# A change to a kernel

A Trainium2 kernel in Tile. Each change is traced through the code before it is run; then its result is given, and at the end why.

## The inputs

From the reference program:

~~~python
D_MODEL = 2048
BATCH = 1
SEQ = 256
DEPTH = 1
DIFF_HEADS = 8
DIFF_D = 64
NSA_HEADS = 8
NSA_KV = 2
NSA_GROUP = NSA_HEADS // NSA_KV
NSA_DK = 128
NSA_DV = 128
CMP_LEN = 32
CMP_STRIDE = 16
CMP_HIDDEN = 256
SLC_LEN = 64
SLC_TOPK = 16
WINDOW = 512
N_BUCKETS = 32
MAX_DISTANCE = 128
D_FF = 5632
CONV_W = 3
Q_BLOCK = 128
EPS = 1e-6
NEG = -1e30
FORCE = 1e30
TINY = 1e-30
DIFF_QK = DIFF_HEADS * 2 * DIFF_D
DIFF_V = DIFF_HEADS * 2 * DIFF_D
NSA_Q = NSA_HEADS * NSA_DK
NSA_K = NSA_KV * NSA_DK
NSA_V = NSA_KV * NSA_DV
N_GATES = NSA_HEADS * 3
SPLIT_SIZES = (DIFF_QK, DIFF_QK, DIFF_V, NSA_Q, NSA_K, NSA_V, NSA_K, NSA_V, NSA_K, NSA_V, N_GATES)
IN_COLS = 2 * DIFF_QK + DIFF_V + NSA_Q + 3 * (NSA_K + NSA_V) + N_GATES
MIX_WIDTH = DIFF_HEADS * 2 * DIFF_D + NSA_HEADS * NSA_DV
N_MIXERS = 2
N_A_LAYERS = (DEPTH + N_MIXERS - 1) // N_MIXERS
N_B_LAYERS = DEPTH // N_MIXERS
HGRN_EXPAND = 128
HGRN_HEADS = D_MODEL // HGRN_EXPAND
HGRN_KEY_DIM = HGRN_HEADS * HGRN_EXPAND
def setup_inputs(seed=0):
    out = dict(first_inputs(seed))
    for name, value in second_inputs(seed + 1).items():
        if name != "x":
            out[name + "_2"] = value
    return out
def setup_inputs(seed=0):
    import zlib
    import numpy as np
    out = dict(_drawn_inputs(seed))
    spreads = {}
    factors = {'lambda_q2': 51.384,
     'cmp_pos_k': 8.0,
     'conv_b': 5.499,
     'hgrn_gnorm_2': 16.437,
     'norm_pre_mix_2': 3.585,
     'norm_post_mix_2': 4.931,
     'norm_pre_ffn_2': 4.331,
     'norm_post_ffn_2': 23.139}
    for name, (base, spread) in spreads.items():
        noise = np.random.default_rng([zlib.crc32(name.encode()), seed]).standard_normal(out[name].shape)
        drawn = base * np.exp(spread * noise) if base else spread * noise
        out[name] = __import__('jax').numpy.asarray(drawn.astype(out[name].dtype))
    for name, factor in factors.items():
        out[name] = (out[name] * factor).astype(out[name].dtype)
    return out
~~~

## The kernel

This version passes the check below. Parts that the changes do not touch are left out, as marked.

~~~python
import math
from collections import deque
from contextlib import ExitStack
import numpy as np
import concourse.bass as bass
import concourse.tile as tile
from concourse import mybir
from concourse._compat import with_exitstack
F32 = mybir.dt.float32
F32R = mybir.dt.float32r
I32 = mybir.dt.int32
AF = mybir.ActivationFunctionType
ALU = mybir.AluOpType
AX = mybir.AxisListType
P = 128
T = 256
D = 2048
KB = D // P
DFF = 5632
FB = DFF // P
EPS = 1e-6
NEG = -1e30
# ... lines 23 to 29 stand in the diff
LOAD_AHEAD = 4
# ... lines 31 to 34 left out
    return bass.AP(tensor=a.tensor, offset=a.offset + off, ap=[list(a.ap[0])] + [list(d) for d in dims])
class Background:
    def __init__(self):
        self.tasks = deque()
        self.count = 0
    def add(self, gen):
        self.tasks.append(gen)
    def step(self):
        for _ in range(len(self.tasks)):
# ... lines 44 to 49 left out
    def tick(self):
        self.count += 1
        if self.count % TICK == 0:
            self.step()
    def flush(self):
        while self.tasks:
            self.step()
class Permits:
    def __init__(self, n):
        self.free = n
    def enter(self, n=1):
        while self.free < n:
            yield
        self.free -= n
    def leave(self, n=1):
        self.free += n
class Operand:
    def __init__(self, hi, lo, ready=False):
        self.hi, self.lo = hi, lo
        self.ready = set(range(FB)) if ready else set()
class Weights:
    def __init__(self, nc, units, ws, wh, wl):
        self.nc, self.units = nc, units
        self.ws, self.wh, self.wl = ws, wh, wl
        self.cur = self.loaded = self.done = 0
        self.raw, self.hi, self.lo = {}, {}, {}
    def load(self, i):
        ap, nkb, ncols, _ = self.units[i]
        t = self.ws.tile([P, UNIT], F32, name="ws")
# ... lines 79 to 83 left out
        _, nkb, ncols, split = self.units[i]
# ... lines 85 to 89 left out
        src = self.raw[i]
        self.nc.scalar.activation(h, src, AF.Copy)
        self.nc.vector.tensor_tensor(l, src, h, op=ALU.subtract)
        self.hi[i], self.lo[i] = h, l
# ... lines 94 to 103 left out
    def take(self):
        i = self.cur
        self.cur += 1
        self.ahead(i)
        raw = self.raw.pop(i)
        if self.units[i][3]:
            return self.hi.pop(i), self.lo.pop(i)
        return raw, None
@with_exitstack
def two_blocks(ctx: ExitStack, tc: tile.TileContext, a: dict, out: bass.AP, dbg=None):
    nc = tc.nc
    bg = Background()
    const = ctx.enter_context(tc.tile_pool(name="const", bufs=1))
    small = ctx.enter_context(tc.tile_pool(name="small", bufs=4))
    ws_p = ctx.enter_context(tc.tile_pool(name="ws", bufs=5))
# ... lines 119 to 152 stand in the diff
    def plan_f(arr, idx, nkb=KB, step=8):
        for k in range(0, nkb, step):
            n = min(step, nkb - k)
            units.append((arr[idx, :, k:k + n, :], n, P, True))
    def plan_wave(arr):
        for k in range(KB):
            units.append((arr[:, k, :], WAVE, P, True))
    def plan_cmp(arr):
# ... lines 161 to 173 stand in the diff
            HSEQ.append(("v", h // 4))
        HSEQ += [(h, 0), (h, 1), (h, 2)]
# ... lines 176 to 185 stand in the diff
    for i in range(8):
# ... lines 187 to 203 stand in the diff
    n = 0
    for h, j in HSEQ[WAVE:]:
        if h == "v":
            plan_v(a["hv"][j], 512)
        else:
            plan_f(a["hin"], n)
            n += 1
# ... lines 211 to 223 stand in the diff
            later(nc.gpsimd.dma_start, t, a[name], lag=lag)
        else:
            nc.gpsimd.dma_start(t, a[name])
        return t
    def later(fn, *args, lag=1):
        def gen():
            for _ in range(lag):
# ... lines 231 to 237 stand in the diff
    f2conv = load_const("f2conv", [P, 2 * FB, 3], lag=60)
    lbr = load_const("lbr", [P, 2, KB], lag=4)
    lb = const.tile([P, 2, KB], F32, name="lb")
    lb1 = const.tile([P, 2, KB], F32, name="lb1")
    def lower_bounds():
# ... lines 243 to 249 left out
        nc.vector.tensor_scalar(lb1, lb, -1.0, 1.0, op0=ALU.mult, op1=ALU.add)
    ones = const.tile([P, P], F32, name="ones")
# ... lines 252 to 258 stand in the diff
        nc.tensor.matmul(ps, l, rh, start=False, stop=last)
    def need(src, k):
# ... lines 261 to 276 stand in the diff
        for k in range(KB):
            if before:
                before(k)
            h, l = W.take()
            need(src, k)
            for b in range(WAVE):
                if k == 0 and b % 2 == 0:
                    pss += mm_ps((0, T), (T, 2 * T))
                ps = pss[b]
                sh, sl, last = src.hi[:, k, :], src.lo[:, k, :], k == KB - 1
                nc.tensor.matmul(ps, h[:, b, :], sh, start=k == 0 and b % 2 == 0, stop=False, skip_group_check=True)
                nc.tensor.matmul(ps, h[:, b, :], sl, start=False, stop=False, skip_group_check=True)
                nc.tensor.matmul(ps, l[:, b, :], sh, start=False, stop=last, skip_group_check=True)
# ... lines 290 to 312 stand in the diff
        nc.vector.tensor_scalar(ms, ps2, scale, EPS, op0=ALU.mult, op1=ALU.add)
        r = small.tile([P, 2], F32, name=name + "_r")
        nc.gpsimd.tensor_tensor(r, ms, half, op=ALU.pow)
        return r
    def diagonals(r):
        dg = small.tile([P, 2, P], F32, name="dg", bufs=2)
        nc.vector.tensor_scalar(dg[:, 0, :], ident, r[:, 0:1], None, op0=ALU.mult)
        nc.scalar.activation(dg[:, 1, :], ident, AF.Copy, scale=r[:, 1:2])
        return dg
    def spread(dg):
# ... lines 323 to 328 stand in the diff
        for t in range(2):
            nc.scalar.activation(on[:, t, :], po[:, t * P:(t + 1) * P], AF.Square, accum_out=ss[:, t:t + 1])
        yield
        rs = rsqrt_of(ss, 1.0 / P, "head")
# ... lines 333 to 340 stand in the diff
        yield
        return pt
# ... lines 343 to 442 stand in the diff
        mhl = Operand(ac.tile([P, KB, T], F32R, name="mh"), ac.tile([P, KB, T], F32R, name="ml"))
        V = ac.tile([P, 2, sum(VW)], F32, name="V")
        kT = ac.tile([P, 2, 2, T], F32, name="kT")
# ... lines 446 to 460 left out
        bias = ac.tile([P, 16, T], F32, name="bias", tag="bias")
# ... lines 462 to 465 left out
        cm = cp.enter_context(tc.tile_pool(name="cm", bufs=1))
# ... lines 467 to 474 left out
        def setup_small():
# ... lines 476 to 491 left out
            nc.vector.tensor_scalar(lam, lam, LAM_INIT, None, op0=ALU.add)
# ... lines 493 to 499 stand in the diff
        def evac_cmp(i, g, ps):
            evac(kcs[:, i, g, :], ps)
        def gather_blocks(i):
            yield
            yield
            for g in range(2):
                b = cm.tile([P, 32, NCMP], F32, name="blk")
                cols = slice(g * NCMP, (g + 1) * NCMP)
                nc.vector.tensor_tensor(b, view(kcs[:, i, g, :], 0, [[1, 32], [16, NCMP]]),
                                        pos[:, i, :, None].to_broadcast([P, 32, NCMP]), op=ALU.add)
                yield
                nc.scalar.activation(bh[i][:, :, cols], b, AF.Copy)
                yield
                nc.vector.tensor_tensor(bl[i][:, :, cols], b, bh[i][:, :, cols], op=ALU.subtract)
                yield
            gathered.add(i)
        gathered = set()
        for i in range(2):
            for g in range(2):
# ... lines 519 to 528 stand in the diff
            for t in range(2):
                nc.scalar.activation(V[:, t, o:o + VW[c]], pss[t], AF.Copy, scale=fr.r[:, t:t + 1])
# ... lines 531 to 535 left out
            have_v.add(c)
# ... lines 537 to 542 stand in the diff
            for l in range(32):
                if l % 4 == 0:
                    h, lo = W.take()
# ... lines 546 to 552 left out
        at = hp.enter_context(tc.tile_pool(name="at", bufs=2))
        q3 = hp.enter_context(tc.tile_pool(name="q3", bufs=3))
        state = set()
        def finish_cmp():
            yield
            hg = at.tile([2 * NCMP, 2, T], F32, name="hg", bufs=1)
            nc.scalar.activation(hg, hps[:2 * NCMP, :].rearrange("p (a b) -> p a b", a=2), AF.Gelu_apprx_tanh)
# ... lines 560 to 573 stand in the diff
            nc.vector.tensor_copy(kcc, ps[:, :n])
            yield
            for g in range(2):
                ps = bg_ps()
                for b in range(2):
# ... lines 579 to 584 stand in the diff
        VD = [24 + 256 + P * i for i in range(4)] + [24 + 256 + 512 + 256 + P * i for i in range(4)]
        def softmax_stats(n):
            return (small.tile([P, n], F32, name="mx"), small.tile([P, n], F32, name="ng"),
                    small.tile([P, n], F32, name="sm"), small.tile([P, n], F32, name="rc"))
# ... lines 589 to 594 left out
        def split_out(kb, src, gain=1.0):
# ... lines 596 to 601 left out
        def nsa_head(i, q):
            g = i // 4
            bh = bias[:, 8 + i, :]
# ... lines 605 to 610 stand in the diff
                nc.tensor.matmul(psB[:, s * P:(s + 1) * P], q[:, :P], kT[:, s, g, :P], start=True, stop=True)
# ... lines 612 to 620 left out
            for s in range(2):
# ... lines 622 to 627 stand in the diff
                nc.scalar.activation(c_[:, t, :], c_[:, t, :], AF.Exp, bias=ng[:, t:t + 1])
# ... lines 629 to 643 left out
            for s in range(2):
                for t, (lo, hi) in enumerate(((0, P), (P, 384))):
                    nc.vector.tensor_scalar(s_[:, s, lo:hi], s_[:, s, lo:hi], rg[:, 1 + s, t:t + 1], None,
# ... lines 647 to 652 stand in the diff
                    src = s_[:, s, (0, P, T)[j]:(0, P, T)[j] + P]
                    nc.tensor.transpose(ps[:, j * P:(j + 1) * P], src, ident)
                nc.tensor.transpose(ps[:, 384:], pc[:, s, :], ident)
                d = at.tile([P, 512], F32, name="pT", bufs=4)
                if s == 0:
                    nc.scalar.activation(d, ps, AF.Copy)
# ... lines 659 to 665 stand in the diff
                nc.tensor.matmul(po, V[:, 0, o:o + P], pT[s][:, :T], start=s == 0, stop=False)
                nc.tensor.matmul(po[:, P:], V[:, 1, o:o + P], pT[s][:, T:384], start=False, stop=False)
            for t in range(2):
                nc.tensor.matmul(po[:, t * P:(t + 1) * P], vcc[:, g, :], pT[t][:NCMP, 384:], start=False,
# ... lines 670 to 679 stand in the diff
                nc.tensor.matmul(pss[m][:, P:384], qk[r, 0, P:], qk[r, 1, :], start=True, stop=True)
                nc.tensor.matmul(pss[m][:, :P], qk[r, 0, :P], qk[r, 1, :P], start=True, stop=True)
            yield
            mx, ng, sm, rc = softmax_stats(4)
            s_ = at.tile([P, 2, 384], F32, name="s_", bufs=3)
            for m in range(2):
# ... lines 686 to 691 stand in the diff
                    j = 2 * m + t
                    nc.scalar.activation(s_[:, m, lo:hi], s_[:, m, lo:hi], AF.Exp, bias=ng[:, j:j + 1],
                                         accum_out=sm[:, j:j + 1])
# ... lines 695 to 697 left out
            for t, (lo, hi) in enumerate(((0, P), (P, 384))):
                nc.vector.tensor_scalar(s_[:, 1, lo:hi], s_[:, 1, lo:hi], rc[:, 2 + t:3 + t], None, op0=ALU.mult)
# ... lines 700 to 712 stand in the diff
            nc.tensor.matmul(po[:, P:T], aT[:, P:T], V[:, 0, v], start=True, stop=False)
            nc.tensor.matmul(po[:, P:T], aT[:, T:384], V[:, 1, v], start=False, stop=True)
# ... lines 715 to 720 stand in the diff
            evac(q, ps, P ** -0.5)
            bg.add(nsa_head(i, q))
# ... lines 723 to 726 left out
        for i in range(8):
            if i in (1, 4, 5):
                c = {1: 1, 4: 2, 5: 3}[i]
                later(evac_v, v_chunk(hhl, VW[c]), c)
            later(start_nsa, i, block(hhl))
# ... lines 732 to 742 stand in the diff
            z0 = 1 if centred else 2
            zs = [fc.tile([P, T + 2], F32, name=f"z{i}") for i in range(3)]
            for z in zs:
                nc.vector.memset(z[:, 0:z0], 0.0)
                if centred:
# ... lines 748 to 773 stand in the diff
                nc.scalar.activation(s, u, AF.Silu if centred else AF.Gelu_apprx_tanh)
                gated[i // 2] = s
# ... lines 776 to 782 stand in the diff
                nc.vector.tensor_mul(u, gated.pop(f), u)
                yield
                yield
                nc.scalar.activation(ahl.hi[:, f, :], u, AF.Copy)
                yield
# ... lines 788 to 812 stand in the diff
        gn = hc.tile([P, 1], F32, name="gn")
# ... lines 814 to 817 left out
        def gate_in(h, j, ps, lag=1):
# ... lines 819 to 838 left out
        def recur(h):
# ... lines 840 to 844 left out
            ks = ht.tile([P, T], F32, name="ks")
# ... lines 846 to 852 left out
            def keys(m):
# ... lines 854 to 867 stand in the diff
                    nc.tensor.matmul(ps[:, t * P:(t + 1) * P], kk[:, t * P:(t + 1) * P],
# ... lines 869 to 872 left out
# ... lines 873 to 878 stand in the diff
                tot = nt
                yield
# ... lines 881 to 894 stand in the diff
# ... lines 895 to 898 left out
            pt = yield from head_norm(po, ht)
            while 1 not in inputs[h]:
# ... lines 901 to 906 stand in the diff
            nc.vector.tensor_tensor(mhl.lo[:, h, :], u, mhl.hi[:, h, :], op=ALU.subtract)
            mhl.ready.add(h)
# ... lines 909 to 915 left out
        for n, (h, j) in enumerate(HSEQ):
# ... lines 917 to 932 stand in the diff
    nf = np.maximum(n, 1).astype(np.float32)
# ... lines 934 to 946 left out
def _layout(v):
    def blocks(w, nkb=KB):
        return w.reshape(nkb, P, -1, P).transpose(2, 1, 0, 3)
    def rows(w):
        return w.reshape(-1, P, w.shape[-1]).transpose(1, 0, 2)
# ... lines 952 to 963 stand in the diff
    o["win_va"] = cols[:, :, :VW[0]]
# ... lines 965 to 970 left out
# ... lines 971 to 988 stand in the diff
    seq += [(h, 3) for h in range(KB - 4, KB)]
    hin = np.concatenate([parts[j][:, h, :] for h, j in seq], 1)
# ... lines 991 to 1003 stand in the diff
    from concourse.bass_utils import run_bass_kernel_spmd
    arrays = _layout({k: np.asarray(v) for k, v in inputs.items()})
    arrays.update(_constants())
# ... lines 1007 to 1015 stand in the diff
~~~

## The check

Each version is built for the chip and then run in the instruction-level simulator with its race detector on. The run must end, and the outputs must be finite and agree with the reference within bounds. A version can fail by a data race, a semaphore race, a deadlock, NaN or inf, wrong values, a read of memory that it has not written, or a refusal by the build. The simulator fills memory that was never written with NaN and refuses most reads of bytes that still belong to an earlier tile. Tile gives a tile its slot at its first write; tiles of one tag take their slots in the order in which the code first writes them, while other ready work may be reordered; a deadlock over slots is found when the kernel is built. The race detector takes semaphore waits and drains, with what follows from them, as order. Queue order serves between TensorE's matmuls and transposes, except in the row-tile case below; on another engine it does not order a compute instruction's write after an earlier compute instruction's read, whatever the distance. It also counts as data races, when nothing orders them, two engines on one PSUM bank and 32-partition quadrant, reads included; two matmuls from different row tiles of one tiling mode into one bank and quadrant; and two Pool instructions in which different Q7 cores both read or both write the same 16 partitions, the cores being counted from each operand's start partition. A wait on an engine's compute instruction covers its earlier compute instructions. Most reads of SBUF or PSUM bytes last written under another tensor's name are refused, padding included.

## Change 1, to the kernel above

~~~diff
--- before.py
+++ after.py
@@ -23,7 +23,8 @@
 TINY = 1e-30
 LAM_INIT = 0.8 - 0.6 * math.exp(-0.3 * 0)
 NCMP = 15
-WAVE = 6
+WAVE = 8
+CH = 512
 UNIT = 1024
 VW = [408, 384, 384, 384]
 LEVELS = [1, 2, 4, 8, 16, 32, 64]
@@ -119,34 +120,37 @@
     wh_p = ctx.enter_context(tc.tile_pool(name="wh", bufs=3))
     wl_p = ctx.enter_context(tc.tile_pool(name="wl", bufs=3))
     act_p = ctx.enter_context(tc.tile_pool(name="acts", bufs=1))
-    ps_mm = ctx.enter_context(tc.tile_pool(name="ps_mm", bufs=3, space=bass.MemoryType.PSUM))
-    ps_bg = ctx.enter_context(tc.tile_pool(name="ps_bg", bufs=5, space=bass.MemoryType.PSUM))
+    ps_mm = ctx.enter_context(tc.tile_pool(name="ps_mm", bufs=4, space=bass.MemoryType.PSUM))
+    ps_bg = ctx.enter_context(tc.tile_pool(name="ps_bg", bufs=4, space=bass.MemoryType.PSUM))
     dram = ctx.enter_context(tc.tile_pool(name="dram", bufs=1, space=bass.MemoryType.DRAM))
     ctx.enter_context(tc.manual_schedule())
     mm_use = {}
-    mm_free = [3]
-    lent = [0]
+    mm_free = Permits(4)
+    banks = Permits(4)
+    lend = [0, False]
     def mm_ps(*cuts):
-        left = [len(cuts), mm_free]
-        if not mm_free[0] and lent[0]:
-            lent[0] -= 1
-            left[1] = None
-            t = bg_ps()
+        if not mm_free.free and lend[0] and banks.free:
+            t, owner = bg_ps(), banks
         else:
-            while not mm_free[0]:
+            while not mm_free.free:
                 assert bg.tasks
                 bg.step()
-            mm_free[0] -= 1
-            t = ps_mm.tile([P, 512], F32, name="mm")
+            t, owner = ps_mm.tile([P, 512], F32, name="mm"), mm_free
+        owner.free -= 1
+        if owner is banks:
+            lend[0] -= 1
         views = [t[:, a:b] for a, b in cuts]
+        left = [len(cuts), owner]
         for v in views:
             mm_use[id(v)] = (v, left)
         return views
     def evacuated(v):
         left = mm_use.pop(id(v))[1]
         left[0] -= 1
-        if left[1]:
-            left[1][0] += not left[0]
+        if not left[0]:
+            left[1].free += 1
+            if left[1] is banks and lend[1]:
+                lend[0] += 1
     def bg_ps():
         return ps_bg.tile([P, 512], F32, name="bg")
     units = []
@@ -161,13 +165,11 @@
         for l in range(0, 32, 4):
             units.append((arr[:, l:l + 4, :], 4, 2 * P, True))
     def plan_v(arr, width):
-        for k in range(0, KB, 2):
+        for k in range(0, arr.shape[1], 2):
             units.append((arr[:, k:k + 2, :], 2, width, True))
-    def plan_d(arr, idx):
-        k = 0
-        for n in (8, 8, 7, 7, 7, 7):
-            units.append((arr[idx, :, k:k + n, :], n, P, True))
-            k += n
+    def plan_t(arr):
+        for k in range(KB):
+            units.append((arr[:, k, :], 2, CH, True))
     HSEQ = []
     for h in range(KB):
         if h % 4 == 0:
@@ -176,10 +178,8 @@
         if h < KB - 4:
             HSEQ.append((h, 3))
     HSEQ += [(h, 3) for h in range(KB - 4, KB)]
-    HSEQ = HSEQ[1:8] + HSEQ[:1] + HSEQ[8:]
+    HSEQ = HSEQ[1:9] + HSEQ[:1] + HSEQ[9:]
     plan_wave(a["win_w"])
-    for i in range(2):
-        plan_f(a["win_f"], i)
     plan_v(a["win_va"], VW[0])
     plan_cmp(a["cw1k"])
     plan_cmp(a["cw1v"])
@@ -187,17 +187,17 @@
         if i in (1, 4, 5):
             plan_v(a["win_vb"][{1: 0, 4: 1, 5: 2}[i]], 384)
         for j in range(3):
-            plan_f(a["win_f"], 2 + 3 * i + j)
+            plan_f(a["win_f"], 3 * i + j)
     def plan_out(w, rest):
-        plan_wave(w)
-        for i in range(KB - WAVE):
-            plan_f(rest, i)
+        plan_t(w)
+        for c in range(2):
+            plan_v(rest[c], CH)
     def plan_ffn(w, up, down):
         plan_wave(w)
         for i in range(2 * FB - WAVE):
             plan_f(up, i)
-        for i in range(KB):
-            plan_d(down, i)
+        for c in range(4):
+            plan_v(down[c], CH)
     plan_out(a["wout_w"], a["wout"])
     plan_ffn(a["wup_w"], a["wup"], a["wdown"])
     plan_wave(a["hin_w"])
@@ -211,13 +211,14 @@
     plan_out(a["hout_w"], a["hout"])
     plan_ffn(a["f2in_w"], a["f2in"], a["f2out"])
     W = Weights(nc, units, ws_p, wh_p, wl_p)
-    x = act_p.tile([P, KB, T], F32, name="x")
-    def slot(s, name, dtype=F32R):
-        return act_p.tile([P, KB, T], dtype, name=name, tag=s)
+    x = act_p.tile([P, 2, D], F32, name="x")
+    def slot(s, name, shape=(P, KB, T), dtype=F32R):
+        return act_p.tile(list(shape), dtype, name=name, tag=s)
     W.load(0)
     W.loaded = 1
-    for k, n in ((0, 1), (1, 1), (2, 2), (4, 4), (8, 4), (12, 4)):
-        nc.scalar.dma_start(x[:, k:k + n, :], a["xT"][:, k:k + n, :])
+    xv = a["x"].rearrange("(t p) d -> p t d", t=2)
+    for o, n in ((0, 128), (128, 384), (512, 512), (1024, 1024)):
+        nc.scalar.dma_start(x[:, :, o:o + n], xv[:, :, o:o + n])
     def load_const(name, shape, dtype=F32, lag=0):
         t = const.tile(shape, dtype, name="c_" + name)
         if lag:
@@ -231,7 +232,7 @@
                 yield
             fn(*args)
         bg.add(gen())
-    gains = load_const("gains", [P, 8, KB])
+    gains = load_const("gains", [P, 4, KB])
     ident = load_const("ident", [P, P])
     convw = load_const("convw", [P, 2 * FB, 3], lag=60)
     convb = load_const("convb", [P, 2 * FB], lag=60)
@@ -252,7 +253,7 @@
     nc.vector.memset(ones, 1.0)
     half = const.tile([P, 2], F32, name="half")
     nc.vector.memset(half, -0.5)
-    G_PRE1, G_POST1, G_PREF1, G_POSTF1, G_PRE2, G_POST2, G_PREF2, G_POSTF2 = range(8)
+    G_PRE1, G_PREF1, G_PRE2, G_PREF2 = range(4)
     def mm3(ps, h, l, rh, rl, first, last):
         nc.tensor.matmul(ps, h, rh, start=first, stop=False)
         nc.tensor.matmul(ps, h, rl, start=False, stop=False)
@@ -261,16 +262,14 @@
         while k not in src.ready:
             assert bg.tasks
             bg.step()
-    def block(src, nkb=KB):
+    def block(src):
         ps, = mm_ps((0, T))
-        k = 0
-        for n in ([8, 8] if nkb == KB else [8, 8, 7, 7, 7, 7]):
-            h, l = W.take()
-            for j in range(n):
-                need(src, k)
-                mm3(ps, h[:, j, :], l[:, j, :], src.hi[:, k, :], src.lo[:, k, :], k == 0, k == nkb - 1)
-                k += 1
-                bg.tick()
+        for k in range(KB):
+            if k % 8 == 0:
+                h, l = W.take()
+            need(src, k)
+            mm3(ps, h[:, k % 8, :], l[:, k % 8, :], src.hi[:, k, :], src.lo[:, k, :], k == 0, k == KB - 1)
+            bg.tick()
         return ps
     def wave(src, before=None, after=None):
         pss = []
@@ -290,23 +289,33 @@
                 bg.tick()
                 if b == 2 and after:
                     after(k)
-        lent[0] = 2
+        lend[0] = 2
         return pss
-    def v_chunk(src, width):
+    def mm3_t(ps, src, k, t, h, l, first, last):
+        xh, xl = src.hi[:, k, t * P:(t + 1) * P], src.lo[:, k, t * P:(t + 1) * P]
+        nc.tensor.matmul(ps, xh, h, start=first, stop=False)
+        nc.tensor.matmul(ps, xh, l, start=False, stop=False)
+        nc.tensor.matmul(ps, xl, h, start=False, stop=last)
+        for _ in range(2):
+            bg.tick()
+    def v_chunk(src, width, nkb=KB):
         pss = [mm_ps((0, width))[0] for _ in range(2)]
-        for u in range(KB // 2):
+        for k in range(nkb):
+            if k % 2 == 0:
+                h, l = W.take()
+            need(src, k)
+            for t, ps in enumerate(pss):
+                mm3_t(ps, src, k, t, h[:, k % 2, :], l[:, k % 2, :], k == 0, k == nkb - 1)
+        return pss
+    def wave_t(src):
+        pss = [[mm_ps((0, CH))[0] for _ in range(2)] for _ in range(2)]
+        for k in range(KB):
             h, l = W.take()
-            for j in range(2):
-                k = 2 * u + j
-                for t, ps in enumerate(pss):
-                    xh = src.hi[:, k, t * P:(t + 1) * P]
-                    xl = src.lo[:, k, t * P:(t + 1) * P]
-                    nc.tensor.matmul(ps, xh, h[:, j, :], start=k == 0, stop=False)
-                    nc.tensor.matmul(ps, xh, l[:, j, :], start=False, stop=False)
-                    nc.tensor.matmul(ps, xl, h[:, j, :], start=False, stop=k == KB - 1)
-                bg.tick()
-                bg.tick()
-                bg.tick()
+            need(src, k)
+            for c in range(2):
+                for t in range(2):
+                    mm3_t(pss[c][t], src, k, t, h[:, c, :], l[:, c, :], k == 0, k == KB - 1)
+        lend[0] = 2
         return pss
     def rsqrt_of(ps2, scale, name):
         ms = small.tile([P, 2], F32, name=name + "_ms")
@@ -323,6 +332,10 @@
         ps = bg_ps()[:, :T]
         nc.tensor.matmul(ps, ones, dg.rearrange("p a b -> p (a b)"), start=True, stop=True)
         return ps
+    def total(ss, name):
+        s2 = small.tile([P, 2], F32, name=name)
+        nc.vector.tensor_reduce(s2, ss, axis=AX.X, op=ALU.add)
+        return s2
     def head_norm(po, pool):
         ss = small.tile([P, 2], F32, name="hss")
         on = pool.tile([P, 2, P], F32, name="on")
@@ -333,8 +346,10 @@
         yield
         for t in range(2):
             nc.scalar.activation(on[:, t, :], po[:, t * P:(t + 1) * P], AF.Copy, scale=rs[:, t:t + 1])
+        banks.leave()
         yield
         yield
+        yield from banks.enter()
         pt = bg_ps()[:, :T]
         for t in range(2):
             nc.tensor.transpose(pt[:, t * P:(t + 1) * P], on[:, t, :], ident)
@@ -343,100 +358,88 @@
     class Front:
         def __init__(self, g, h):
             self.g, self.h = g, h
-            self.ps = bg_ps()
-            self.sq = {}
+            self.ss = small.tile([P, 2, 4], F32, name="fss")
             self.R = self.r = None
         def make(self, k):
+            ps = bg_ps()[:, :T]
+            for t in range(2):
+                nc.tensor.transpose(ps[:, t * P:(t + 1) * P], x[:, t, k * P:(k + 1) * P], ident)
             gk = gains[:, self.g, k:k + 1]
-            nc.scalar.activation(self.h.hi[:, k, :], x[:, k, :], AF.Copy, scale=gk)
-            nc.vector.scalar_tensor_tensor(self.h.lo[:, k, :], x[:, k, :], gk, self.h.hi[:, k, :],
+            nc.scalar.activation(self.h.hi[:, k, :], ps, AF.Copy, scale=gk)
+            nc.vector.scalar_tensor_tensor(self.h.lo[:, k, :], ps, gk, self.h.hi[:, k, :],
                                            op0=ALU.mult, op1=ALU.subtract)
-            self.sq[k] = small.tile([P, T], F32, name="sq", bufs=3)
-            nc.scalar.activation(self.sq[k], x[:, k, :], AF.Square)
             self.h.ready.add(k)
-        def stat(self, k):
-            sq = self.sq.pop(k)
-            for t in range(2):
-                nc.tensor.matmul(self.ps[:, t:t + 1], sq[:, t * P:(t + 1) * P], ones[:, 0:1],
-                                 start=k == 0 and t == 0, stop=k == KB - 1, skip_group_check=True)
+        def squares(self, c):
+            for t in range(2):
+                sq = small.tile([P, CH], F32, name="sq", bufs=2)
+                nc.scalar.activation(sq, x[:, t, c * CH:(c + 1) * CH], AF.Square, accum_out=self.ss[:, t, c:c + 1])
         def factor(self):
-            self.r = rsqrt_of(self.ps[:, 0:2], 1.0 / D, "front")
+            self.r = rsqrt_of(total(self.ss, "fs"), 1.0 / D, "front")
             self.dg = diagonals(self.r)
         def finish(self):
             self.R = fr_p.tile([P, T], F32, name="R")
             nc.scalar.activation(self.R, spread(self.dg), AF.Copy)
     fr_p = ctx.enter_context(tc.tile_pool(name="fr", bufs=2))
     class Back:
-        def __init__(self, g, yg):
-            self.g, self.yg = g, yg
-            self.acc = fr_p.tile([P, T], F32, name="acc", bufs=1)
-        def evac(self, m, ps):
-            gm = gains[:, self.g, m:m + 1]
-            if m == 0:
-                nc.scalar.activation(self.acc, ps, AF.Square)
-                nc.scalar.activation(self.yg[:, m, :], ps, AF.Copy, scale=gm)
-                evacuated(ps)
-                return
-            sq = small.tile([P, T], F32, name="sq", bufs=3)
-            nc.scalar.activation(sq, ps, AF.Square)
-            nc.scalar.activation(self.yg[:, m, :], ps, AF.Copy, scale=gm)
+        def __init__(self, name, yg):
+            self.yg = yg
+            self.gb = slot("B", "gb", (P, D), F32)
+            g = a[name]
+            nc.gpsimd.dma_start(self.gb, bass.AP(tensor=g.tensor, offset=g.offset, ap=[[0, P], [1, D]]))
+            self.ss = small.tile([P, 2, 4], F32, name="bss")
+        def square(self, c, t, ps):
+            sq = small.tile([P, CH], F32, name="sq", bufs=2)
+            nc.scalar.activation(sq, ps, AF.Square, accum_out=self.ss[:, t, c:c + 1])
+        def gain(self, c, t, ps):
+            cols = slice(c * CH, (c + 1) * CH)
+            nc.vector.tensor_mul(self.yg[:, t, cols], ps, self.gb[:, cols])
             evacuated(ps)
-            if m < KB - 1:
-                nc.vector.tensor_add(self.acc, self.acc, sq)
-            else:
-                self.last = sq
-            if m == KB - 2:
-                later(self.partial, lag=2)
-        def sums(self, s, first):
-            for t in range(2):
-                nc.tensor.matmul(self.ps[:, t:t + 1], s[:, t * P:(t + 1) * P], ones[:, 0:1],
-                                 start=first and t == 0, stop=not first, skip_group_check=True)
-        def partial(self):
-            self.ps = bg_ps()
-            self.sums(self.acc, True)
-        def factor(self):
-            self.sums(self.last, False)
-            return spread(diagonals(rsqrt_of(self.ps[:, 0:2], 1.0 / D, "back")))
-        def residual(self, R, k, n):
-            y = self.yg[:, k:k + n, :]
-            nc.vector.tensor_tensor(y, y, R[:, None, :].to_broadcast([P, n, T]), op=ALU.mult)
-            nc.vector.tensor_add(x[:, k:k + n, :], x[:, k:k + n, :], y)
-    GROUPS = {0: 1, 1: 1, 2: 2, 4: 2, 6: 2, 8: 2, 10: 2, 12: 2, 14: 2}
-    def boundary(back, g, h):
-        R = back.factor() if back else None
+        def evac(self, c, pss):
+            for t, ps in enumerate(pss):
+                self.square(c, t, ps)
+                self.gain(c, t, ps)
+        def factor(self, pss):
+            for t, ps in enumerate(pss):
+                self.square(3, t, ps)
+            self.r = rsqrt_of(total(self.ss, "bs"), 1.0 / D, "back")
+        def residual(self, o, n):
+            for t in range(2):
+                xs = x[:, t, o:o + n]
+                nc.vector.scalar_tensor_tensor(xs, self.yg[:, t, o:o + n], self.r[:, t:t + 1], xs,
+                                               op0=ALU.mult, op1=ALU.add)
+    def boundary(back, pss, g, h):
         fr = Front(g, h)
-        made = [0]
-        def upto(k):
-            while made[0] <= min(k, KB - 1):
-                m = made[0]
-                if m in GROUPS and back:
-                    back.residual(R, m, GROUPS[m])
-                fr.make(m)
-                made[0] += 1
+        if back:
+            back.factor(pss)
+            for k in range(2):
+                back.residual(k * P, P)
+        for k in range(2):
+            if back:
+                back.gain(3, k, pss[k])
+            fr.make(k)
+        def before(k):
+            if back and k % 2 == 0 and k < KB - 2:
+                back.residual((k + 2) * P, 2 * P)
         def after(k):
-            if k == 0:
-                fr.stat(0)
-            if k < KB - 1:
-                fr.stat(k + 1)
+            if k < KB - 2:
+                fr.make(k + 2)
+            c = {2: 0, 6: 1, 10: 2, 13: 3}.get(k)
+            if c is not None:
+                fr.squares(c)
             if k == KB - 2:
                 fr.factor()
             if k == KB - 1:
                 fr.finish()
-        pss = wave(h, lambda k: upto(k + 2), after)
-        return fr, pss
-    def out_blocks(src, g, pool, tag):
-        pss = wave(src)
-        back = Back(g, pool.tile([P, KB, T], F32, name="yg", tag=tag))
-        for m, ps in enumerate(pss):
-            later(back.evac, m, ps)
-        for m in range(WAVE, KB):
-            ps = block(src)
-            if m < KB - 1:
-                later(back.evac, m, ps)
-            else:
-                bg.flush()
-                back.evac(m, ps)
-        return back
+        return fr, wave(h, before, after)
+    def out_chunks(src, name, pool, tag):
+        pss = wave_t(src)
+        back = Back(name, pool.tile([P, 2, D], F32, name="yg", tag=tag))
+        for c in range(2):
+            later(back.evac, c, pss[c])
+        later(back.evac, 2, v_chunk(src, CH))
+        pss = v_chunk(src, CH)
+        bg.flush()
+        return back, pss
     with ExitStack() as ph:
         ac = ph.enter_context(tc.tile_pool(name="ac", bufs=1))
         hhl = Operand(slot("A", "hh"), slot("B", "hl"))
@@ -493,7 +496,7 @@
             nc.vector.tensor_scalar(g08, subln, 1.0 - LAM_INIT, None, op0=ALU.mult)
             lower_bounds()
         later(setup_small, lag=24)
-        fr, pss = boundary(None, G_PRE1, hhl)
+        fr, pss = boundary(None, None, G_PRE1, hhl)
         def evac(dst, ps, scale=1.0):
             nc.vector.scalar_tensor_tensor(dst, ps, scale, fr.R, op0=ALU.mult, op1=ALU.mult)
             evacuated(ps)
@@ -519,10 +522,9 @@
                 later(evac_cmp, i, g, pss[2 * i + g])
         for g in range(2):
             later(evac, kT[:, 0, g, :], pss[4 + g])
-        bg.add(gather_blocks(0))
-        for g in range(2):
-            later(evac, kT[:, 1, g, :], block(hhl))
-        bg.add(gather_blocks(1))
+            later(evac, kT[:, 1, g, :], pss[6 + g])
+        for i in range(2):
+            bg.add(gather_blocks(i))
         have_v = set()
         def evac_v(pss, c):
             o = sum(VW[:c])
@@ -537,6 +539,7 @@
         later(evac_v, v_chunk(hhl, VW[0]), 0)
         while len(gathered) < 2:
             bg.step()
+        lend[0] = 0
         hps, = mm_ps((0, 512))
         for i in range(2):
             o = hps[:2 * NCMP, i * T:(i + 1) * T]
@@ -560,14 +563,17 @@
             evacuated(hps)
             yield
             yield
+            yield from banks.enter()
             ps = bg_ps()
             n = 2 * NCMP
             for i in range(4):
                 nc.tensor.transpose(ps[:, i * n:(i + 1) * n], hg[:, i // 2, (i % 2) * P:(i % 2 + 1) * P], ident[:n, :n])
             hT = at.tile([P, 2, 2, n], F32, name="hT", bufs=1)
             nc.scalar.activation(hT, ps[:, :4 * n].rearrange("p (a b c) -> p a b c", a=2, b=2), AF.Copy)
-            yield
-            yield
+            banks.leave()
+            yield
+            yield
+            yield from banks.enter()
             ps = bg_ps()
             for b in range(2):
                 nc.tensor.matmul(ps[:, :n], cw2[:, 0, b, :], hT[:, 0, b, :], start=b == 0, stop=b == 1)
@@ -579,6 +585,7 @@
                     nc.tensor.matmul(ps[:NCMP, :P], hT[:, 1, b, g * NCMP:(g + 1) * NCMP],
                                      cw2[:, 1, b, :], start=b == 0, stop=b == 1)
                 nc.vector.tensor_copy(vcc[:, g, :], ps[:NCMP, :P])
+            banks.leave()
             state.add("cmp")
         bg.add(finish_cmp())
         VS = {0: 24, 1: 24 + 256 + 512}
@@ -605,6 +612,7 @@
             while "cmp" not in state:
                 yield
             yield from heads.enter()
+            yield from banks.enter(2)
             psA, psB = bg_ps(), bg_ps()
             for s in range(2):
                 nc.tensor.matmul(psA[:, s * T:(s + 1) * T], q[:, P:], kT[:, s, g, :], start=True, stop=True)
@@ -622,6 +630,7 @@
                 score_max(s_[:, s, :P], psB[:, s * P:(s + 1) * P], bh[:, P:], mx[:, 2 + 2 * s:3 + 2 * s])
                 score_max(s_[:, s, P:], psA[:, s * T:(s + 1) * T], bh, mx[:, 3 + 2 * s:4 + 2 * s])
             nc.vector.tensor_scalar(ng, mx, -1.0, None, op0=ALU.mult)
+            banks.leave(2)
             yield
             pc = pcs[i % 2]
             for t in range(2):
@@ -647,6 +656,7 @@
                                             op0=ALU.mult)
             yield
             pT = []
+            yield from banks.enter(2)
             for s in range(2):
                 ps = bg_ps()
                 for j in range(3):
@@ -659,7 +669,9 @@
                 else:
                     nc.vector.tensor_copy(d, ps)
                 pT.append(d)
-            yield
+            banks.leave(2)
+            yield
+            yield from banks.enter()
             po = bg_ps()[:, :T]
             for s in range(2):
                 o = VS[g] + s * P
@@ -670,10 +682,12 @@
                                  stop=t == 1)
             yield
             yield from split_out(2 * i, po)
+            banks.leave()
             heads.leave()
         def diff_head(i, qk):
             bh = bias[:, i, :]
             yield from heads.enter()
+            yield from banks.enter(2)
             pss = [bg_ps() for _ in range(2)]
             for m in range(2):
                 r = slice(64 * m, 64 * m + 64)
@@ -686,6 +700,7 @@
                 score_max(s_[:, m, :P], pss[m][:, :P], bh[:, P:], mx[:, 2 * m:2 * m + 1])
                 score_max(s_[:, m, P:], pss[m][:, P:384], bh, mx[:, 2 * m + 1:2 * m + 2])
             nc.vector.tensor_scalar(ng, mx, -1.0, None, op0=ALU.mult)
+            banks.leave(2)
             yield
             for m in range(2):
                 for t, (lo, hi) in enumerate(((0, P), (P, 384))):
@@ -700,13 +715,16 @@
                 nc.vector.scalar_tensor_tensor(s_[:, 0, lo:hi], s_[:, 0, lo:hi], rc[:, t:t + 1], s_[:, 1, lo:hi],
                                                op0=ALU.mult, op1=ALU.add)
             yield
+            yield from banks.enter()
             ps = bg_ps()
             for j in range(3):
                 o = (0, P, T)[j]
                 nc.tensor.transpose(ps[:, j * P:(j + 1) * P], s_[:, 0, o:o + P], ident)
             aT = at.tile([P, 512], F32, name="pT", bufs=4)
             nc.scalar.activation(aT[:, :384], ps[:, :384], AF.Copy)
-            yield
+            banks.leave()
+            yield
+            yield from banks.enter()
             po = bg_ps()
             v = slice(VD[i], VD[i] + P)
             nc.tensor.matmul(po[:, :P], aT[:, :P], V[:, 0, v], start=True, stop=True)
@@ -715,6 +733,7 @@
             yield
             pt = yield from head_norm(po, at)
             yield from split_out(2 * i + 1, pt, g08)
+            banks.leave()
             heads.leave()
         def start_nsa(i, ps):
             q = q3.tile([P, T], F32, name="nq")
@@ -732,11 +751,11 @@
             qk = q3.tile([P, 2, T], F32, name="dqk")
             later(start_diff, i, block(hhl), qk, 0)
             later(start_diff, i, block(hhl), qk, 1)
-        back = out_blocks(mhl, G_POST1, ac, "bias")
+        back, pss = out_chunks(mhl, "g_post1", ac, "bias")
         hp.close()
         hhl = Operand(slot("A", "hh"), slot("B", "hl"))
-        fr, pss = boundary(back, G_PREF1, hhl)
-    def ffn(hhl, fr, pss, cw, cb, centred, gp):
+        fr, pss = boundary(back, pss, G_PREF1, hhl)
+    def ffn(hhl, fr, pss, cw, cb, centred, post):
         with ExitStack() as ph:
             fc = ph.enter_context(tc.tile_pool(name="fc", bufs=1))
             ft = ph.enter_context(tc.tile_pool(name="ft", bufs=4))
@@ -748,26 +767,29 @@
                     nc.vector.memset(z[:, T + 1:], 0.0)
             ahl = Operand(fc.tile([P, FB, T], F32R, name="ah"), fc.tile([P, FB, T], F32R, name="al"))
             gated = {}
+            lend[:] = 3, True
             def conv(i, ps):
-                z = zs[i % 3]
+                while not zs:
+                    yield
+                z = zs.pop()
                 nc.vector.tensor_tensor(z[:, z0:z0 + T], ps, fr.R, op=ALU.mult)
                 evacuated(ps)
+                yield
                 u = ft.tile([P, T], F32, name="u")
-                taps = [(0, 0), (1, 1), (2, 2)]
-                j, o = taps[2]
                 if cb is not None:
-                    nc.vector.tensor_scalar(u, z[:, o:o + T], cw[:, i, j:j + 1], cb[:, i:i + 1],
-                                            op0=ALU.mult, op1=ALU.add)
+                    nc.scalar.activation(u, z[:, 2:2 + T], AF.Identity, scale=cw[:, i, 2:3], bias=cb[:, i:i + 1])
                 else:
-                    nc.vector.tensor_scalar(u, z[:, o:o + T], cw[:, i, j:j + 1], None, op0=ALU.mult)
-                for j, o in taps[:2]:
-                    nc.vector.scalar_tensor_tensor(u, z[:, o:o + T], cw[:, i, j:j + 1], u,
+                    nc.scalar.activation(u, z[:, 2:2 + T], AF.Copy, scale=cw[:, i, 2:3])
+                yield
+                for j in range(2):
+                    nc.vector.scalar_tensor_tensor(u, z[:, j:j + T], cw[:, i, j:j + 1], u,
                                                    op0=ALU.mult, op1=ALU.add)
+                zs.append(z)
                 return u
             def gate_task(i, ps, lag=1):
                 for _ in range(lag):
                     yield
-                u = conv(i, ps)
+                u = yield from conv(i, ps)
                 yield
                 yield
                 s = ft.tile([P, T], F32, name="s", bufs=2)
@@ -776,7 +798,7 @@
             def up_task(i, ps, lag=1):
                 for _ in range(lag):
                     yield
-                u = conv(i, ps)
+                u = yield from conv(i, ps)
                 f = i // 2
                 while f not in gated:
                     yield
@@ -788,25 +810,23 @@
                 nc.vector.tensor_tensor(ahl.lo[:, f, :], u, ahl.hi[:, f, :], op=ALU.subtract)
                 ahl.ready.add(f)
             for i in range(WAVE):
-                bg.add((up_task if i % 2 else gate_task)(i, pss[i], 1 + i))
+                bg.add((up_task if i % 2 else gate_task)(i, pss[i], 1 + 6 * (i // 2) + i % 2))
             for i in range(WAVE, 2 * FB):
                 bg.add((up_task if i % 2 else gate_task)(i, block(hhl)))
-            back = Back(gp, slot("A", "yg", F32))
-            for m in range(KB):
-                ps = block(ahl, FB)
-                if m < KB - 1:
-                    later(back.evac, m, ps)
-                else:
-                    bg.flush()
-                    back.evac(m, ps)
-        return back
-    back = ffn(hhl, fr, pss, convw, convb, False, G_POSTF1)
+            back = Back(post, slot("A", "yg", (P, 2, D), F32))
+            for c in range(3):
+                later(back.evac, c, v_chunk(ahl, CH, FB))
+            pss = v_chunk(ahl, CH, FB)
+            bg.flush()
+            lend[:] = 0, False
+        return back, pss
+    back, pss = ffn(hhl, fr, pss, convw, convb, False, "g_postf1")
     with ExitStack() as ph:
         hc = ph.enter_context(tc.tile_pool(name="hc", bufs=1))
         hp = ExitStack()
         ht = hp.enter_context(tc.tile_pool(name="ht", bufs=3))
         hhl = Operand(slot("B", "hh"), hc.tile([P, KB, T], F32R, name="hl2", tag="hl2"))
-        fr, pss = boundary(back, G_PRE2, hhl)
+        fr, pss = boundary(back, pss, G_PRE2, hhl)
         mhl = Operand(slot("A", "mh"), hc.tile([P, KB, T], F32R, name="ml2"))
         masks = hc.tile([P, len(LEVELS), P], I32, name="masks")
         nc.gpsimd.dma_start(masks, a["masks"])
@@ -854,14 +874,17 @@
                 nc.scalar.activation(kk.rearrange("p (b s i) -> p b s i", s=2, i=m),
                                      view(lv, 0, [[2 * m, T // (2 * m)], [3 * T + m, 2], [1, m]]), AF.Copy)
             keys(1)
+            yield from banks.enter()
             ps = bg_ps()
             for t in range(2):
                 nc.tensor.matmul(ps[:, t * P:(t + 1) * P], ks[:, t * P:(t + 1) * P], q[:, t * P:(t + 1) * P],
                                  start=True, stop=True)
             yield
             nc.scalar.activation(Md, ps[:, :T].rearrange("p (t s) -> p t s", t=2), AF.Copy)
+            banks.leave()
             yield
             for n, m in enumerate(LEVELS):
+                yield from banks.enter()
                 ps = bg_ps()
                 nb = P // (2 * m)
                 for t in range(2):
@@ -873,6 +896,7 @@
                 yield
                 nc.vector.copy_predicated(Md, masks[:, n:n + 1, :].to_broadcast([P, 2, P]),
                                           ps[:, :T].rearrange("p (t s) -> p t s", t=2))
+                banks.leave()
                 up_v = view(lv, 0, [[2 * T + m, 2], [2 * m, 2 * nb2], [1, m]])
                 tv_f = tot.rearrange("p a b -> p (a b)")
                 nc.vector.tensor_tensor(up_v, up_v, view(tv_f, 1, [[-1, 2], [2, 2 * nb2], [0, m]]), op=ALU.mult)
@@ -881,14 +905,17 @@
                 if m < P // 2:
                     keys(2 * m)
                     yield
+            yield from banks.enter()
             ps = bg_ps()
             nc.tensor.matmul(ps[:, :P], lv[:, 0, :P], lv[:, 2, P:], start=True, stop=True)
             nc.tensor.matmul(ps[:, P:T], lv[:, 3, P:], lv[:, 1, :P], start=True, stop=True)
             yield
             nc.scalar.activation(view(M, P, [[1, T]]), ps[:, :T], AF.Copy)
+            banks.leave()
             while h // 4 not in have_v:
                 yield
             yield
+            yield from banks.enter()
             po = bg_ps()
             vt, vo = have_v[h // 4], (h % 4) * P
             for t in range(2):
@@ -901,6 +928,7 @@
                 yield
             u = ht.tile([P, T], F32, name="ou")
             nc.vector.scalar_tensor_tensor(u, pt, gn, sig[:, 1, :], op0=ALU.mult, op1=ALU.mult)
+            banks.leave()
             yield
             nc.scalar.activation(mhl.hi[:, h, :], u, AF.Copy)
             yield
@@ -917,16 +945,21 @@
             if h == "v":
                 later(evac_hv, v_chunk(hhl, 512), j)
             else:
-                bg.add(gate_in(h, j, pss[n] if n < WAVE else block(hhl), 1 + n // 2 if n < WAVE else 1))
-        back = out_blocks(mhl, G_POST2, hc, "hl2")
+                bg.add(gate_in(h, j, pss[n] if n < WAVE else block(hhl), 1 + n if n < WAVE else 1))
+        lend[0] = 0
+        back, pss = out_chunks(mhl, "g_post2", hc, "hl2")
         hp.close()
         hhl = Operand(slot("A", "hh"), slot("B", "hl"))
-        fr, pss = boundary(back, G_PREF2, hhl)
-    back = ffn(hhl, fr, pss, f2conv, None, True, G_POSTF2)
-    R = back.factor()
-    for k in range(0, KB, 4):
-        back.residual(R, k, 4)
-        nc.sync.dma_start(out[:, k:k + 4, :], x[:, k:k + 4, :])
+        fr, pss = boundary(back, pss, G_PREF2, hhl)
+    back, pss = ffn(hhl, fr, pss, f2conv, None, True, "g_postf2")
+    back.factor(pss)
+    for o in range(0, D, CH):
+        if o == CH:
+            for t in range(2):
+                back.gain(3, t, pss[t])
+        back.residual(o, CH)
+        for t in range(2):
+            (nc.sync if t else nc.scalar).dma_start(out[t * P:(t + 1) * P, o:o + CH], x[:, t, o:o + CH])
 def _constants():
     delta = 255 - np.arange(384)
     n = np.maximum(delta, 0)
@@ -952,12 +985,12 @@
     def feats(g):
         return g.reshape(-1, P).T
     o = {}
-    o["xT"] = rows(v["x"][0].T)
+    o["x"] = v["x"][0]
     w = v["w_in"][0]
     dq, dk, dv, nq, kc, vc, ks, vs, kw, vw, g = np.split(
         w, np.cumsum([1024, 1024, 1024, 1024, 256, 256, 256, 256, 256, 256]), axis=1)
-    fb = [kw] + [m[:, P * i:P * i + P] for i in range(8) for m in (nq, dq, dk)]
-    o["win_w"] = rows(np.concatenate([kc, vc, ks], 1))
+    fb = [m[:, P * i:P * i + P] for i in range(8) for m in (nq, dq, dk)]
+    o["win_w"] = rows(np.concatenate([kc, vc, ks, kw], 1))
     o["win_f"] = blocks(np.concatenate(fb, 1))
     cols = np.concatenate([g, vs[:, :P], vw[:, :P], dv[:, :512], vs[:, P:], vw[:, P:], dv[:, 512:]], 1)
     cols = rows(cols)
@@ -971,18 +1004,23 @@
     o["lq"] = np.stack([v["lambda_q1"][0], v["lambda_q2"][0], v["lambda_k1"][0], v["lambda_k2"][0]], 1)
     o["relb"] = v["rel_bias"]
     o["gains"] = np.stack([feats(v[n][0]) for n in (
-        "pre_mix_norm", "post_mix_norm", "pre_ffn_norm", "post_ffn_norm",
-        "norm_pre_mix_2", "norm_post_mix_2", "norm_pre_ffn_2", "norm_post_ffn_2")], 1)
+        "pre_mix_norm", "pre_ffn_norm", "norm_pre_mix_2", "norm_pre_ffn_2")], 1)
+    for n, name in (("g_post1", "post_mix_norm"), ("g_postf1", "post_ffn_norm"),
+                    ("g_post2", "norm_post_mix_2"), ("g_postf2", "norm_post_ffn_2")):
+        o[n] = v[name][0]
+    def chunks(w):
+        r = rows(w)
+        return r.reshape(P, r.shape[1], -1, CH).transpose(2, 0, 1, 3)
     wo = v["w_out"][0].reshape(2, 8, P, D)[::-1].transpose(1, 0, 2, 3).reshape(D, D)
     nw = WAVE * P
-    o["wout_w"], o["wout"] = rows(wo[:, :nw]), blocks(wo[:, nw:])
+    o["wout_w"], o["wout"] = rows(wo[:, :2 * CH]), chunks(wo[:, 2 * CH:])
     def paired(w):
         return np.stack([w[..., :DFF].reshape(-1, FB, P), w[..., DFF:].reshape(-1, FB, P)], 2)
     up = paired(v["w_up"][0]).reshape(D, 2 * DFF)
     o["wup_w"], o["wup"] = rows(up[:, :nw]), blocks(up[:, nw:])
     o["convw"] = paired(v["conv_w"][0]).reshape(3, 2 * FB, P).transpose(2, 1, 0)
     o["convb"] = paired(v["conv_b"]).reshape(2 * FB, P).T
-    o["wdown"] = blocks(v["w_down"][0], FB)
+    o["wdown"] = chunks(v["w_down"][0])
     w = v["hgrn_w_in_2"][0]
     parts = [w[:, D * j:D * j + D].reshape(D, KB, P) for j in (0, 1, 2, 4)]
     seq = [(h, j) for h in range(KB) for j in range(4) if h < KB - 4 or j < 3]
@@ -991,13 +1029,13 @@
     o["hin_w"], o["hin"] = rows(hin[:, :nw]), blocks(hin[:, nw:])
     o["hv"] = rows(w[:, 3 * D:4 * D]).reshape(P, KB, 4, 512).transpose(2, 0, 1, 3)
     wo = v["hgrn_w_out_2"][0]
-    o["hout_w"], o["hout"] = rows(wo[:, :nw]), blocks(wo[:, nw:])
+    o["hout_w"], o["hout"] = rows(wo[:, :2 * CH]), chunks(wo[:, 2 * CH:])
     o["lbr"] = v["hgrn_lower_bounds_2"].reshape(2, KB, P).transpose(2, 0, 1)
     o["gnorm"] = v["hgrn_gnorm_2"][0][:, None]
     up = paired(v["ffn_w_in_2"][0]).reshape(D, 2 * DFF)
     o["f2in_w"], o["f2in"] = rows(up[:, :nw]), blocks(up[:, nw:])
     o["f2conv"] = paired(v["ffn_w_conv_2"][0]).reshape(3, 2 * FB, P).transpose(2, 1, 0)
-    o["f2out"] = blocks(v["ffn_w_out_2"][0], FB)
+    o["f2out"] = chunks(v["ffn_w_out_2"][0])
     return {k: np.ascontiguousarray(x) for k, x in o.items()}
 def kernel(**inputs):
     import concourse.bacc as bacc
@@ -1007,9 +1045,8 @@
     nc = bacc.Bacc("TRN2", target_bir_lowering=False, num_devices=1)
     aps = {k: nc.dram_tensor(f"in_{k}", v.shape, mybir.dt.from_np(v.dtype), kind="ExternalInput").ap()
            for k, v in arrays.items()}
-    out = nc.dram_tensor("out_0", (P, KB, T), F32, kind="ExternalOutput").ap()
+    out = nc.dram_tensor("out_0", (T, D), F32, kind="ExternalOutput").ap()
     with tile.TileContext(nc) as tc:
         two_blocks(tc, aps, out)
     r = run_bass_kernel_spmd(nc, [{f"in_{k}": v for k, v in arrays.items()}], core_ids=[0])
-    got = r.results[0]["out_0"]
-    return np.ascontiguousarray(got.transpose(2, 1, 0).reshape(1, T, D))
+    return r.results[0]["out_0"].reshape(1, T, D)
~~~

### Trace

1. The hunks, in order.
- `WAVE` 6 to 8, new `CH = 512`.
- `ps_mm` and `ps_bg` get 4 banks each. `mm_free` and `banks` become `Permits(4)`, and `lend` lets `mm_ps` borrow a `bg` tile.
- Weight plans: `plan_t`, `plan_v` over `arr.shape[1]`, `plan_d` removed, `HSEQ` rotated by 8.
- `x` becomes `[P, 2, D]`, loaded in four column ranges. `gains` becomes `[P, 4, KB]`.
- `block`, `mm3_t`, `v_chunk`, `wave_t`, `total`.
- `banks.enter/leave` in all background tasks.
- `Front` transposes `x` into a `bg` tile. `Back` holds `gb` in tag "B" and `yg` as `[P, 2, D]`. New `boundary`, `out_chunks`.
- `conv` takes `z` from a list and moves one tap to ScalarE.
- Final loop, host layout, output `(T, D)`.

2. Weight units against takes. `win_w` is kc, vc, ks, kw: 1024 columns, 8 blocks, equal to `UNIT`. `win_f` has 24 blocks, indexed `3 * i + j` up to 23. `plan_t` gives 16 units of 2 x 512, and `wave_t` takes 16. `plan_out` adds 2 x 8 units, and two `v_chunk` calls take 8 each. Down: 4 chunks x 22 units, and `v_chunk(ahl, CH, FB)` takes on even k of 44, which is 22. `HSEQ[1:9]` is (0,0..3), (1,0..3), matching the first 8 entries of the host `seq`. All counts agree.

3. PSUM in a wave. Eight blocks take 4 `mm` tiles; 4 + 4 banks is 8. Each `make` takes a `bg_ps()` without a permit, and its two readers are written straight after it. `mm3_t` writes at most 512 fp32 columns, which is one bank. In `boundary`, `back.gain(3, k, pss[k])` frees both held tiles before `wave` asks for four. During a wave the only borrowed `bg` tiles are those of chunk 2 or 3, and they are evacuated earlier in program order.

4. Operand legality in the new norm code. `tensor_mul(yg, ps, gb)` and `make`'s `scalar_tensor_tensor` each have one PSUM tensor input. ScalarE and VectorE read the same bank in `make` and `evac`; both reads are of one tile, and Tile orders two engines on one bank of a tile. The `gb` DMA repeats its source only, and the Trainium skill, DMA: Bandwidth & Descriptors, allows a repeated source. `Copy` with a pointer scale already stands in `diagonals`. The Trainium skill, ScalarE: Activation LUTs, gives ACTIVATE per-partition pointers for both scale and bias, which covers `Identity`.

5. Boundary by hand. Residuals for columns 0..255 precede `make(0)` and `make(1)`. `before(0)` covers 256..511, then `after(0)` and `after(1)` make blocks 2 and 3. `before(8)` covers 1280..1535. `before(10)` covers 1536..1791, the first columns of chunk 3, whose gain was written before the wave. `before(12)` ends at 2047, and `after(13)` makes block 15. `squares(0..3)` come at k = 2, 6, 10, 13, each after its 512 columns are updated. `factor` at k = 14 reads all 8 entries of `fss`. In the final loop `gain(3)` is at `o == CH`, ahead of `residual(1536)`.

6. Tag "B", one slot: hl, gb, hl, gb, hh, gb, hl, gb. Is `gb` written while `hl` is live? In `out_chunks` the DMA follows `wave_t`, and the last reader of `hhl` is the final `block`, before it. Is the next `hl` written while `gb` is live? In `boundary`:
`for k in range(2):` / `back.gain(3, k, pss[k])` / `fr.make(k)`.
At the second boundary `h.lo` is `slot("B", "hl")`. The program order is `gain(3,0)`, `make(0)`, `gain(3,1)`, `make(1)`.
- `make(0)` makes the first write of the new "B" tile, `self.h.lo[:, 0, :]`, on VectorE. It needs the only slot.
- The slot is released after all readers of `gb`, and the last is `gain(3,1)`, `tensor_mul(..., self.gb[:, cols])`, also on VectorE and written later.

7. Is that a cycle? By data, `gain(3,1)` needs only `pss[1]` and `gb`; it does not depend on `make(0)`. A scheduler that moves ready work ahead would release the slot. The kernel, however, enters `ctx.enter_context(tc.manual_schedule())`. The Trainium skill does not say what that mode does. The code shows what it is used for: work is interleaved by hand through `bg.step()`, and this change adds `Permits` so that no bank is requested in program order before its reader is written. That bookkeeping only matters if written order is kept per engine. The Trainium skill, PSUM — Partial Sum Buffer, states that the VectorE queue is strict FIFO. With written order kept, the `lo` write waits for a release that needs an instruction behind it on the same queue. That is a slot cycle, visible at build time.

8. The same pattern elsewhere. At `G_PREF1` and `G_PREF2`, `lo` is in "B", giving the VectorE case. At `G_PRE2`, `hi` is `slot("B", "hh")`, written on ScalarE, so it waits for `gain(3,1)`. VectorE's `lo` write of `make(0)` reads that `hi` and stands ahead of `gain(3,1)`, closing the loop through two engines. Also `yg` of the FFN is in "A" while the new operand there uses "B" and `hl2`, so "A" has no clash.

9. FFN rotation. `zs.pop()` and `zs.append(z)` bracket all accesses, so at most three convs are inside. `u` has 4 slots and is first written in code order. An up `u` lives until its `lo` write, several steps. With lags 1, 2, 7, 8, 13, 14, 19, 20 the wave pairs are six steps apart. Later blocks can run ahead with `lend` at 3, so a fifth live `u` or third live `s` is possible; `TICK` is among the lines left out. This would also be a slot deadlock, and later than step 6.

10. Permits. `head_norm` leaves for `po` and enters for `pt`, and both callers leave afterwards. `finish_cmp` holds one permit over three tiles, each read straight after its write. `nsa_head` takes at most 2. After the first wave `lend[0] = 2` lends two banks to `v_chunk`, which `evac_v` frees. `spread` takes a `bg` tile without a permit and reads it at once. Enter and leave counts balance in the printed lines.

11. SBUF. `x` stays 16 KiB, and `gb` and `yg` reuse 16 KiB tags or `bias`/`hl2`. `sq` goes from 3 x 1 KiB to 2 x 2 KiB, and `acc` is dropped. Growth is under 1 KiB.

12. Weighing. Indices, weight counts and arithmetic hold. The one fault traced is tag "B": the new operand's first write precedes, in written order on VectorE, the last read of `gb`, with one slot. It is met at the second `boundary`, and at build time, before any race or value could show. It lapses only if the manual mode still lifts `gain(3,1)` ahead of the blocked write. The `u`/`s` overflow is second, possible only, and of the same kind. The forecast is a deadlock over slots.

Verdict before the run: it deadlocks (chance of passing: 22 in 100).

### Result

The version deadlocked.

~~~text
DeadlockException: Deadlock detected!
Tile blk_824 (needed by I-825, InstTensorTensor from kernel.py::511) is waiting for a slot of tag 'blk' (without tag= or offset=, a tile's tag is its name) of pool 'cm' (bufs=1); all of that tag's slots are held by blk_822.
Tile ws_898 (needed by I-899, InstDMACopy from kernel.py::82) is waiting for a slot of tag 'ws' (without tag= or offset=, a tile's tag is its name) of pool 'ws' (bufs=5); all of that tag's slots are held by ws_784, ws_810, ws_834, ws_858, ws_880.
If the tiles on a line above must be live at the same time, raise bufs= for their tag or give some of them another tag.
  line 1049, in kernel: with tile.TileContext(nc) as tc:
~~~

## Trying a fix

The message says I-825, a VectorE InstTensorTensor, is to write blk_824 while blk_822 holds the only `blk` slot of `cm`. The change removed two `block(hhl)` calls between the gathers, so `bg.add(gather_blocks(i))` starts both together. Task 0 writes `b` and yields; task 1 writes its `b` before task 0's `tensor_tensor(bl...)` has read the first. VectorE keeps written order under `manual_schedule`, so the release stands behind the waiting write. The line for ws_898, with its five held slots, is likely a consequence. The second gather must start after the first; waiting on `gathered` costs no SBUF. The same slip stands in `boundary`: `make(0)` first writes tag "B" (or follows such a write) before `gain(3, 1)` reads `gb`; both gains must come first.

~~~diff
--- before.py
+++ after.py
@@ -414,7 +414,8 @@
             for k in range(2):
                 back.residual(k * P, P)
+        if back:
+            for k in range(2):
+                back.gain(3, k, pss[k])
         for k in range(2):
-            if back:
-                back.gain(3, k, pss[k])
             fr.make(k)
         def before(k):
@@ -504,4 +505,6 @@
             evac(kcs[:, i, g, :], ps)
         def gather_blocks(i):
+            while len(gathered) < i:
+                yield
             yield
             yield
~~~

Task 1 now waits until `gathered` holds 0, so each `blk` is read in full before the next is written, and the loop `while len(gathered) < 2` still steps both to their end. In `boundary` every `gb` read precedes the first write of the new "B" tile, with no new tile or bank. The remaining risk is a later fault hidden so far: the `u` and `s` rotation in the FFN, or tiles of left-out lines whose interleaving changed. Chance of passing: 72 in 100.

The patched version passed the check.

The pass confirms that one gather at a time, with both gains first, builds and gives right values; the patched version was not run on a chip. It cures the fault for the check. It gives up the overlap of the two gathers and the alternation of gain and `make`. A second `blk` slot should also separate the tiles, if SBUF has room for it; that was not run. The `boundary` hunk was not tested alone, so its cycle is not proven.

## Why change 1 failed

The deciding rule is that a one-slot tag holds one live tile, as the message's slot line shows. The Trainium skill, PSUM — Partial Sum Buffer, gives VectorE a strict FIFO queue; that `tc.manual_schedule()` keeps written order is inferred from the result. In the kernel before the change, two `block(hhl)` calls of 16 k-steps each stood between the two adds and ticked the background, which let the first gather move on.

On a chip. The build stops while the instructions are being ordered, so no program exists and nothing reaches a chip.

The trace in hindsight. The trace reached the outcome by a wrong cause. It never examined the hunk adding both `gather_blocks` tasks; step 1 omits it, and its "in all background tasks" is false, since `gather_blocks` has no `banks.enter` or `banks.leave`.

Steps 6 to 8 found another cycle, tag "B" against `gb`, which the message does not name. The patched version writes both `back.gain(3, k, pss[k])` calls before `fr.make(0)`, so it lacks that order; whether it deadlocks alone is not run.

Step 12 is false in "It is met at the second `boundary`": the build stopped earlier, at the `blk` clash, which follows the first `boundary`. Step 7 inferred that written order is kept, which the result supports. Step 9 rested on the left-out `TICK`; the patched version keeps those `u` and `s` lines and passes, so that doubt closes.

To carry over. When a change moves two `bg.add` calls of one generator next to each other, step both by hand and count the live tiles of each tag against `bufs`. Where written order is kept per engine, no access that a slot's release waits for may stand behind the write that waits for the slot, either on the same engine or through instructions on other engines that wait for that write.
